# A change to a kernel

A Trainium2 kernel in raw Bass. Each change is traced through the code before it is run; then its result is given, and at the end why.

## The inputs

From the reference program:

~~~python
D_MODEL = 1024
BATCH = 1
SEQ = 256
DEPTH = 1
CHUNK = 64
EPS = 1e-6
GLA_HEADS = 4
GLA_DK = 64
GLA_DV = 128
GLA_GATE_RANK = 16
GLA_GATE_TAU = 16.0
GLA_GATE_BIAS_INIT = 2.0
ATT_HEADS = 8
ATT_DH = 64
N_BACK_CHUNKS = 8
BAND_CHUNKS = N_BACK_CHUNKS + 1
REL_CLIP = 256
MASK_VALUE = -1e30
N_EXPERTS = 32
TOP_K = 4
D_FF = D_MODEL
SWIGLU_ALPHA = 1.702
SWIGLU_LIMIT = 7.0
MOE_BLOCK = 256
GLA_QK_W = GLA_HEADS * GLA_DK
GLA_V_W = GLA_HEADS * GLA_DV
ATT_W = ATT_HEADS * ATT_DH
MIX_W = GLA_V_W + ATT_W
IN_SIZES = (GLA_QK_W, GLA_QK_W, GLA_V_W, GLA_GATE_RANK, GLA_V_W, ATT_W, ATT_W, ATT_W)
IN_W = sum(IN_SIZES)
IN_SPLITS = [int(s) for s in np.cumsum(IN_SIZES)[:-1]]
kernel_name = "hybrid_gla_bandattn_moe_block"
_drawn_inputs = setup_inputs
def setup_inputs(seed: int = 0) -> dict:
    key = jax.random.key(seed)
    ks = jax.random.split(key, 17)
    f32 = jnp.float32
    L, D = DEPTH, D_MODEL
    nrm = lambda k, shape, s: jax.random.normal(k, shape, f32) * s
    return {
        "x": nrm(ks[0], (BATCH, SEQ, D), 1.0),
        "norm1_g": 1.0 + nrm(ks[1], (L, D), 0.02),
        "w_in": nrm(ks[2], (L, D, IN_W), D ** -0.5),
        "gla_gate_up": nrm(ks[3], (L, GLA_GATE_RANK, GLA_QK_W), GLA_GATE_RANK ** -0.5),
        "gla_gate_bias": GLA_GATE_BIAS_INIT + nrm(ks[4], (L, GLA_QK_W), 0.1),
        "gla_norm_g": 1.0 + nrm(ks[5], (L, GLA_DV), 0.02),
        "q_norm_g": 1.0 + nrm(ks[6], (L, ATT_DH), 0.02),
        "k_norm_g": 1.0 + nrm(ks[7], (L, ATT_DH), 0.02),
        "rel_bias": nrm(ks[8], (L, ATT_HEADS, 2 * REL_CLIP + 1), 0.3),
        "w_out": nrm(ks[9], (L, MIX_W, D), MIX_W ** -0.5),
        "norm2_g": 1.0 + nrm(ks[10], (L, D), 0.02),
        "router_w": nrm(ks[11], (L, D, N_EXPERTS), D ** -0.5),
        "router_b": nrm(ks[12], (L, N_EXPERTS), 0.01),
        "moe_w_in": nrm(ks[13], (L, N_EXPERTS, D, 2 * D_FF), D ** -0.5),
        "moe_b_in": nrm(ks[14], (L, N_EXPERTS, 2 * D_FF), 0.01),
        "moe_w_out": nrm(ks[15], (L, N_EXPERTS, D_FF, D), D_FF ** -0.5),
        "moe_b_out": nrm(ks[16], (L, N_EXPERTS, D), 0.01),
    }
def setup_inputs(seed=0):
    import zlib
    import numpy as np
    out = dict(_drawn_inputs(seed))
    spreads = {}
    factors = {'q_norm_g': 3.012,
     'k_norm_g': 8.0,
     'moe_b_in': 8.0,
     'moe_b_out': 8.0,
     'gla_norm_g': 2.912,
     'router_b': 2.815}
    for name, (base, spread) in spreads.items():
        noise = np.random.default_rng([zlib.crc32(name.encode()), seed]).standard_normal(out[name].shape)
        drawn = base * np.exp(spread * noise) if base else spread * noise
        out[name] = __import__('jax').numpy.asarray(drawn.astype(out[name].dtype))
    for name, factor in factors.items():
        out[name] = (out[name] * factor).astype(out[name].dtype)
    return out
~~~

## The kernel

This version passes the check below. Parts that the changes do not touch are left out, as marked.

~~~python
import math
from contextlib import ExitStack
import concourse.bass as bass
from concourse import mybir
P = 128
D = 1024
S = 256
T = S // P
CHUNK = 64
NCH = S // CHUNK
KD = D // P
EPS = 1e-6
GH, GDK, GDV, GRANK, GTAU = 4, 64, 128, 16, 16.0
# ... lines 14 to 16 left out
NE, TOPK, F = 32, 4, 1024
ALPHA, LIMIT = 1.702, 7.0
SIG_LIMIT = 1.0 / (1.0 + math.exp(-ALPHA * LIMIT))
GROUP = 512
UNITS = 4
# ... lines 22 to 24 left out
PLACE = {g: i for i, g in enumerate(ORDER)}
GROUP_COL = (1552, 2064, 2576, 0, 512, 1040)
LR_COL = 1024
SLOTS = 64
ROUNDS = S // SLOTS
PAIRS = 2
EPI = 2 * PAIRS
ITERS = NE // EPI
SPARE_F = 2048
ROWS_IN, ROWS_OUT = 2, 4
# ... lines 35 to 57 left out
def build(nc, x, norm1_g, w_in, gla_gate_up, gla_gate_bias, gla_norm_g, q_norm_g, k_norm_g,
          rel_bias, w_out, norm2_g, router_w, router_b, moe_w_in, moe_b_in, moe_w_out,
          moe_b_out, out):
    with ExitStack() as ctx:
        def sb(name, shape, dt=F32):
            return ctx.enter_context(nc.sbuf_tensor(name, shape, dt))
        def sem(name):
            return ctx.enter_context(nc.semaphore(name))
        with nc.sbuf_tensor("below_area", [P, RING * CHUNK_F + T * D], F32):
            with nc.sbuf_tensor("mix_parts", [P, 15104], F32R) as mix_parts:
                mixes = mix_parts[:, :]
# ... lines 69 to 75 left out
        area = sb("area", [P, 15104])
        bias_parts = sb("bias_parts", [P, 3 * D], BF16)
        ident = sb("ident", [P, P])
        later = sb("later", [P, P])
        earlier = sb("earlier", [P, P], BF16)
# ... lines 81 to 86 left out
        slot_iota = slot_count[:, 1:]
# ... lines 88 to 93 left out
        stat = sb("stat", [P, 128])
        gates = sb("gates", [P, T, NE])
# ... lines 96 to 103 left out
        def part(base, off, *dims):
            n = 1
            for d in dims:
                n *= d
            v = base[:, off:off + n]
            if len(dims) == 1:
                return v
            names = "abc"[:len(dims)]
            return v.rearrange("p (%s) -> p %s" % (" ".join(names), " ".join(names)),
                               **{c: d for c, d in zip(names, dims)})
# ... lines 114 to 118 left out
        hT = part(area, 0, KD, S)
        mixT = hT
        proj = part(area, 2048, T, 6 * GROUP)
        proj_parts = mixes[:, 2048:2048 + T * 6 * GROUP]
        o = 8192
        gla_qT = part(area, o, 2, S)
        log_a = part(area, o + 512, T, S)
        decay_tok = part(area, o + 1024, T, S)
        k_dec = part(area, o + 1536, T, S)
        state = part(area, o + 2048, NCH, 2, S)
        x_squares = part(area, 2048, T, D)
        gla_o = part(area, o + 4096, T, GROUP)
        out_gate = part(area, o + 5120, T, GROUP)
        lrT = part(area, o + 6144, S)
        w_lr = part(area, o + 6400, KD, 32)
        gate_up = part(area, o + 4096, S)
        gate_bias = part(area, o + 4352, S)
        z = part(area, o + 4608, T, S)
        params = part(area, o + 6784, P)
        row_gains = area[32:36, o + 6656:o + 6912]
# ... lines 139 to 148 left out
        bias_staged = [part(area, o + 5632, D // 2).bitcast(BF16), part(spare, 5 * SPARE_F + D, D // 2).bitcast(BF16),
                       part(area, o + 5120, D // 2).bitcast(BF16)]
# ... lines 151 to 155 left out
        mix_high[6], mix_low[6] = part(mixes, 1024, 2, GROUP), part(mixes, o + 1024, 2, GROUP)
        mixT_high = part(mixes, 0, KD, S)
        mixT_low = part(mixes, o, KD, S)
        places = [ring[:, s, :] for s in range(RING)] + [part(area, 10240, CHUNK_F), part(area, 6144, CHUNK_F), over_acc]
        sig = part(area, 6144, 2, GROUP)
        actT = part(area, 6144, KD, P)
        lin_c = part(area, 7168, 2, GROUP)
        y_high, y_low = part(mixes, 7168, 2, GROUP), part(mixes, 8192, 2, GROUP)
        act_t = part(area, 8192, 2, GROUP)
        x1 = [part(area, at, T, GROUP) for at in (2048, 5120)]
        x1T = [part(area, at, KD, P) for at in (7168, 9216)]
# ... lines 167 to 175 stand in the diff
        route_tmp = part(area, 14976, T, NE)
        bank = [ctx.enter_context(nc.psum_tensor(f"bank{i}", [P, 512], F32)) for i in range(8)]
        g1_in, g1_turned, g1_ready = map(sem, ("g1_in", "g1_turned", "g1_ready"))
        x_in0, params_in, small_in, router_in, rel_in, bias_in = map(
            sem, ("x_in0", "params_in", "small_in", "router_in", "rel_in", "bias_in"))
        x_in = [x_in0, sem("x_in1")]
# ... lines 182 to 189 left out
        pool_step, ident_ready, consts_ready, pads_ready = map(sem, ("pool_step", "ident_ready", "consts_ready", "pads_ready"))
        bias_step, bias_placed = map(sem, ("bias_step", "bias_placed"))
        vec_step = sem("vec_step")
        sq1, root1, rstd1 = map(sem, ("sq1", "root1", "rstd1"))
        router_scaled = sem("router_scaled")
        params_turned, gains_ready = map(sem, ("params_turned", "gains_ready"))
        hT_psum, hT_written, hT_high_ready, hT_low_ready = map(
            sem, ("hT_psum", "hT_written", "hT_high_ready", "hT_low_ready"))
        w_high_ready, w_low_ready, units_used = map(sem, ("w_high_ready", "w_low_ready", "units_used"))
        proj_ready = sem("proj_ready")
        lr_psum, lr_ready, z_psum, z_ready, abs_z, log_ready = map(sem, ("lr_psum", "lr_ready", "z_psum", "z_ready", "abs_z", "log_ready"))
        qk_squared, qk_summed, qk_root, qk_normed = map(sem, ("qk_squared", "qk_summed", "qk_root", "qk_normed"))
        qkT_psum, qkT_ready = map(sem, ("qkT_psum", "qkT_ready"))
        score_psum, score_ready, max_ready, exp_ready, prob_ready = map(
            sem, ("score_psum", "score_ready", "max_ready", "exp_ready", "prob_ready"))
        glaq_psum, glaq_ready = map(sem, ("glaq_psum", "glaq_ready"))
        rev_psum, rev_exp, kdec_ready = map(sem, ("rev_psum", "rev_exp", "kdec_ready"))
        probT_psum, probT_ready, probT_dve = map(sem, ("probT_psum", "probT_ready", "probT_dve"))
        u_psum, state_ready = map(sem, ("u_psum", "state_ready"))
        att_psum, att_ready = map(sem, ("att_psum", "att_ready"))
        gate_sig, gla_psum, gla_squared, gla_summed, gla_root, gla_normed = map(
            sem, ("gate_sig", "gla_psum", "gla_squared", "gla_summed", "gla_root", "gla_normed"))
        glaT_psum, glaT_ready = map(sem, ("glaT_psum", "glaT_ready"))
        mix_psum, x1_ready, rows_used, first_pick_ready = map(sem, ("mix_psum", "x1_ready", "rows_used", "first_pick_ready"))
        sq2, root2, rstd2 = map(sem, ("sq2", "root2", "rstd2"))
        mix_high_ready, mix_low_ready, mix_units_used = map(sem, ("mix_high_ready", "mix_low_ready", "mix_units_used"))
        att_low_ready, gla_low_ready, gate_applied = map(sem, ("att_low_ready", "gla_low_ready", "gate_applied"))
        sq2_bias, logitT_psum, logitT_ready = map(sem, ("sq2_bias", "logitT_psum", "logitT_ready"))
        x1T_psum, x1T_act, x1T_dve, logit_psum, top_ready, top_expd = map(
            sem, ("x1T_psum", "x1T_act", "x1T_dve", "logit_psum", "top_ready", "top_expd"))
        mask_ready, rank_psum, count_psum, slots_ready, flags_ready = map(
            sem, ("mask_ready", "rank_psum", "count_psum", "slots_ready", "flags_ready"))
        gated_ready, bias_pick_ready = map(sem, ("gated_ready", "bias_pick_ready"))
        chunks_used, route_ready, pack_psum, pack_ready, hidden_psum = map(
            sem, ("chunks_used", "route_ready", "pack_psum", "pack_ready", "hidden_psum"))
        lin_clipped, sig_ready, gate_ready, hidden_ready = map(
            sem, ("lin_clipped", "sig_ready", "gate_ready", "hidden_ready"))
# ... lines 227 to 233 stand in the diff
        def mix_weights(u):
            pair, dh = MIX_UNITS[u]
            return w_out_half[pair // 2][:, 2 * (pair % 2):2 * (pair % 2) + 2, dh * GROUP:(dh + 1) * GROUP]
        HT_ORDER = ((0, 0), (1, 0), (0, 1), (1, 1))
        HT_SPLIT_ORDER = ((0, 0), (0, 1), (1, 0), (1, 1))
        def static(it, n):
# ... lines 240 to 244 left out
        def flag_column(quad, rnd):
            return (rnd - 1) * ITERS + quad
        def all_rounds(eng, run, last=None, more=None):
            for it in range(PLACED_ITERS):
                run(it, it, 0)
            with eng.Fori(PLACED_ITERS, ITERS - 1) as it:
                run(it, it, 0)
            run(ITERS - 1, ITERS - 1, 0)
            eng.wait_ge(flags_ready, 1)
            with eng.If(eng.value_load(flags[0:1, 24:25], min_val=0, max_val=1) != 0):
# ... lines 255 to 257 left out
                eng.reg_mov(done, ITERS)
                for rnd in range(1, ROUNDS):
                    with eng.Fori(0, ITERS) as quad:
                        col = eng.snap(quad + (rnd - 1) * ITERS)
                        flag = eng.value_load(flags[0:1, bass.ds(col, 1)], min_val=0, max_val=1)
                        with eng.If(flag != 0):
                            it = eng.snap(done, min_val=ITERS, max_val=ITERS * ROUNDS)
                            run(it, quad, rnd)
# ... lines 266 to 278 left out
        def _(sp):
# ... lines 280 to 285 left out
            def fill(buf, full, quad, c, piece=None, pieces=1):
# ... lines 287 to 333 left out
            sp.dma_start(gate_bias, bass.AP(gla_gate_bias.tensor, gla_gate_bias.offset, [[0, P], [1, S]])).then_inc(small_in, 16)
# ... lines 335 to 419 left out
            def store(n):
                dh, t = divmod(n, 2)
                cols = slice(dh * GROUP, (dh + 1) * GROUP)
                sp.dma_start(out[0, t * P:(t + 1) * P, cols], acc[:, t, cols]).then_inc(out_stored, 16)
            def store_sums(more_follows):
                for n in range(0 if more_follows else 4):
                    sp.wait_ge(comb_added, 4 * PAIRS * ITERS - 3 + n)
# ... lines 427 to 475 left out
        def _(act):
            act.dma_start(params[0:8, :], norm1_g[0].rearrange("(k p) -> k p", p=P)).then_inc(g1_in, 16)
            units = [0]
            def high_parts(count):
                for n in range(units[0], units[0] + count):
                    at, i = divmod(n, UNITS)
                    g = ORDER[at]
                    act.wait_ge(w_in_full[g] if at else w_first_full[i], 16)
# ... lines 484 to 498 left out
            def project_out(g):
                at = PLACE[g]
                act.wait_ge(units_used, UNITS * (at + 1))
                for t in range(T):
                    act.activation(proj[:, t, g * GROUP:(g + 1) * GROUP], bank[4 + 2 * (at % 2) + t][:, :],
                                   ACT.Copy, scale=stat[:, t:t + 1]).then_inc(proj_ready, 1)
# ... lines 505 to 511 left out
            def roots(g):
                act.wait_ge(qk_summed, 2 * g + 2)
                act.activation(stat[:, 32 + 16 * g:48 + 16 * g], stat[:, 64 + 16 * g:80 + 16 * g], ACT.Sqrt,
                               bias=eps[:, 0:1], scale=1.0 / ADH).then_inc(qk_root, 1)
            def turned(n):
# ... lines 517 to 519 left out
                act.activation(dst[:, 2 * (n % 2):2 * (n % 2) + 2, :],
                               bank[(2, 3, 0, 1)[n]][:, :].rearrange("p (a b) -> p a b", a=2), ACT.Copy,
                               scale=gains[:, gain:gain + 1]).then_inc(qkT_ready, 1)
# ... lines 523 to 536 left out
            def mix_high_parts(count):
                for u in range(mix_units[0], mix_units[0] + count):
                    if u >= SPLITS:
                        act.wait_ge(mix_units_used, u - SPLITS + 1)
                    act.activation(mix_high[u], mix_weights(u), ACT.Copy).then_inc(mix_high_ready, 1)
                mix_units[0] += count
            def heads_mixed(n):
                act.wait_ge(att_psum, n + 1)
                act.activation(mixT_high[:, 4 + 2 * n:6 + 2 * n, :], bank[n][:, :].rearrange("p (a b) -> p a b", a=2),
                               ACT.Copy).then_inc(att_ready, 1)
# ... lines 547 to 558 left out
            act.activation(stat[:, 2:4], stat[:, 0:2], ACT.Sqrt, bias=eps[:, 0:1], scale=1.0 / D).then_inc(root1, 1)
# ... lines 560 to 564 left out
            act.activation(lrT, bank[0][:, 0:S], ACT.Copy).then_inc(lr_ready, 1)
# ... lines 566 to 575 left out
            act.activation(bias_staged[2][0:96, :], bias_raw[0:96, :], ACT.Copy).then_inc(bias_step, 1)
# ... lines 577 to 583 left out
            act.activation(bias_staged[1][0:96, :], bias_raw[0:96, :], ACT.Copy).then_inc(bias_step, 1)
            roots(1)
            act.wait_ge(abs_z, 1)
            act.activation(k_dec, decay_tok, ACT.Exp, scale=-1.0).then_inc(abs_z, 1)
# ... lines 588 to 597 left out
            act.activation(gla_qT, bank[2][:, :].rearrange("p (a b) -> p a b", a=2), ACT.Copy,
                           scale=GDK ** -0.5).then_inc(glaq_ready, 1)
            high_parts(1)
            act.wait_ge(rev_psum, 2)
            act.activation(decay_tok, bank[4][:, :].rearrange("p (t n) -> p t n", t=T), ACT.Exp,
                           scale=1.0 / GTAU).then_inc(rev_exp, 1)
            act.activation(stat[:, 24:32], bank[5][:, 0:8], ACT.Exp, scale=1.0 / GTAU).then_inc(rev_exp, 1)
# ... lines 605 to 639 left out
            act.activation(stat[:, 120:128], stat[:, 112:120], ACT.Sqrt, bias=eps[:, 0:1], scale=1.0 / GDV)\
# ... lines 641 to 644 left out
            for n in range(2):
                act.wait_ge(glaT_psum, n + 1)
                act.activation(mixT_high[:, 2 * n:2 * n + 2, :], bank[4 + n][:, :].rearrange("p (a b) -> p a b", a=2),
                               ACT.Copy, scale=gains[:, GN:GN + 1]).then_inc(glaT_ready, 1)
            mix_high_parts(2)
            def squares_of_x1(dh, t):
                act.wait_ge(x1_ready, 2 * t + dh + 1)
                if dh and t == 0:
                    act.wait_ge(sq2, 1)
                act.activation(squares2[2 * t + dh], x1[dh][:, t, :], ACT.Square,
                               accum_out=stat[:, 32 + 2 * dh + t:33 + 2 * dh + t]).then_inc(sq2, 1)
            def x1_turned(t, half):
                act.wait_ge(x1T_psum, 2 * t + half + 1)
                act.activation(x1T[t][:, 4 * half:4 * half + 4, :],
                               bank[2 + 2 * t + half][:, :].rearrange("p (a b) -> p a b", a=4), ACT.Copy).then_inc(x1T_act, 1)
            def root_of_x1(t):
                act.wait_ge(sq2, 2 * t + 2)
                act.wait_ge(sq2_bias, t + 1)
                act.activation(stat[:, 38 + t:39 + t], stat[:, 34 + t:35 + t], ACT.Sqrt, bias=stat[:, 36 + t:37 + t],
                               scale=1.0 / D).then_inc(root2, 1)
# ... lines 665 to 674 left out
            act.activation(x1T[1][:, 6:8, :], bank[7][:, 0:256].rearrange("p (a b) -> p a b", a=2), ACT.Copy)\
                .then_inc(x1T_act, 1)
            root_of_x1(1)
            for t in range(T):
                act.wait_ge(top_ready, t + 1)
                act.activation(top_exp[:, t, :], top_val[:, t, 0:TOPK], ACT.Exp, bias=stat[:, 4 + t:5 + t])\
                    .then_inc(top_expd, 1)
            def run(it, quad, rnd):
                for a in range(PAIRS):
                    j = it * PAIRS + a
                    for hf in range(2):
                        act.wait_ge(hidden_psum, 4 * j + 2 * hf + 1)
                        act.activation(sig[:, hf, :], bank[hf][:, :], ACT.Sigmoid, scale=ALPHA)\
                            .then_inc(sig_ready, 1)
                    for hf in range(2):
                        act.wait_ge(hiddenT_psum, 2 * j + hf + 1)
                        act.activation(actT[:, 4 * hf:4 * hf + 4, :],
                                       bank[4 + hf][:, :].rearrange("p (a b) -> p a b", a=4), ACT.Copy)\
# ... lines 693 to 702 stand in the diff
            steps = [0]
            def step(ins):
                steps[0] += 1
                ins.then_inc(vec_step, 1)
                dve.wait_ge(vec_step, steps[0])
            dve.wait_ge(g1_turned, 1)
# ... lines 709 to 711 left out
            def low_parts(count):
                for n in range(units[0], units[0] + count):
                    at, i = divmod(n, UNITS)
                    g = ORDER[at]
                    dve.wait_ge(w_high_ready, n + 1)
                    dve.tensor_tensor(w_low[n % SPLITS], w_buf[g][:, 2 * i:2 * i + 2, :], w_high[n % SPLITS],
                                      ALU.subtract)\
                        .then_inc(w_low_ready, 1)
                units[0] += count
            def hT_quarter(n):
# ... lines 722 to 724 left out
                dve.tensor_tensor(hT[:, 4 * half:4 * half + 4, t * P:(t + 1) * P],
                                  bank[2 * t + half][:, :].rearrange("p (c s) -> p c s", c=4),
                                  g.to_broadcast([P, 4, P]), ALU.mult).then_inc(hT_written, 1)
            def hT_low_part(n):
                half, t = HT_SPLIT_ORDER[n]
                dve.wait_ge(hT_high_ready, n + 1)
                at = slice(4 * half, 4 * half + 4), slice(t * P, (t + 1) * P)
                dve.tensor_tensor(hT_low[:, at[0], at[1]], hT[:, at[0], at[1]], hT_high[:, at[0], at[1]],
                                  ALU.subtract).then_inc(hT_low_ready, 1)
            def sums(g):
                for t in range(T):
                    dve.wait_ge(qk_squared, 2 * g + t + 1)
                    dve.tensor_reduce(stat[:, 64 + 16 * g + 8 * t:72 + 16 * g + 8 * t],
                                      square[:, t * GROUP:(t + 1) * GROUP].rearrange("p (h d) -> p h d", h=AH),
                                      AX, ALU.add).then_inc(qk_summed, 1)
            def normalise(g):
                dve.wait_ge(qk_root, g + 1)
                r = stat[:, 32 + 16 * g:48 + 16 * g]
                step(dve.reciprocal(r, r))
                for t in range(T):
                    v = proj[:, t, g * GROUP:(g + 1) * GROUP].rearrange("p (h d) -> p h d", h=AH)
                    rs = stat[:, 32 + 16 * g + 8 * t:40 + 16 * g + 8 * t].unsqueeze(2)
                    dve.tensor_tensor(v, v, rs.to_broadcast([P, AH, ADH]), ALU.mult).then_inc(qk_normed, 1)
            def add_bias(t):
                if t == 0:
                    for b in range(2):
                        dve.wait_ge(score_psum, b + 1)
                        dve.scalar_tensor_tensor(scores[0][:, b::2, :], bank[b][:, :].rearrange("p (a k) -> p a k", a=4),
                                                 ADH ** -0.5, rel[0][:, b::2, ::-1], ALU.mult, ALU.add)\
                            .then_inc(score_ready, 1)
                else:
                    for n in range(4):
                        b, half = n % 2, n // 2
                        dve.wait_ge(score_psum, 3 + n)
                        dve.scalar_tensor_tensor(scores[1][:, 4 * half + b:4 * half + b + 3:2, :],
                                                 bank[n][:, :].rearrange("p (a k) -> p a k", a=2),
                                                 ADH ** -0.5, rel[1][:, 4 * half + b:4 * half + b + 3:2, ::-1],
                                                 ALU.mult, ALU.add).then_inc(score_ready, 1)
            def maxima(t):
# ... lines 764 to 766 left out
                dve.tensor_scalar(m, m, -1.0, None, ALU.mult).then_inc(max_ready, 1)
# ... lines 768 to 793 left out
            dve.reciprocal(stat[:, 0:2], stat[:, 2:4]).then_inc(rstd1, 1)
# ... lines 795 to 831 left out
            dve.scalar_tensor_tensor(log_a, z, 0.0, decay_tok, ALU.min, ALU.subtract).then_inc(log_ready, 1)
# ... lines 833 to 874 left out
            def heads_low(n):
                dve.wait_ge(att_ready, n + 1)
                dve.tensor_tensor(mixT_low[:, 4 + 2 * n:6 + 2 * n, :], bank[n][:, :].rearrange("p (a b) -> p a b", a=2),
                                  mixT_high[:, 4 + 2 * n:6 + 2 * n, :], ALU.subtract).then_inc(att_low_ready, 1)
            heads_low(0)
            dve.wait_ge(gate_sig, 1)
            dve.tensor_tensor(out_gate, out_gate, proj[:, :, 5 * GROUP:6 * GROUP], ALU.mult).then_inc(gate_applied, 1)
# ... lines 882 to 900 left out
            for n in range(2):
                dve.wait_ge(glaT_ready, n + 1)
                dve.scalar_tensor_tensor(mixT_low[:, 2 * n:2 * n + 2, :],
                                         bank[4 + n][:, :].rearrange("p (a b) -> p a b", a=2), gains[:, GN:GN + 1],
                                         mixT_high[:, 2 * n:2 * n + 2, :], ALU.mult, ALU.subtract).then_inc(gla_low_ready, 1)
            mix_low_parts(3)
            def residual(dh, t):
                dve.wait_ge(mix_psum, 2 * t + dh + 1)
                dve.tensor_tensor(x1[dh][:, t, :], bank[(6, 7, 0, 1)[2 * t + dh]][:, :],
                                  acc[:, t, dh * GROUP:(dh + 1) * GROUP], ALU.add).then_inc(x1_ready, 1)
# ... lines 911 to 914 left out
            def inverse_root(t):
                dve.wait_ge(root2, t + 1)
                dve.reciprocal(stat[:, t:t + 1], stat[:, 38 + t:39 + t]).then_inc(rstd2, 1)
# ... lines 918 to 934 left out
            def first_scales(t):
                dve.tensor_scalar(stat[:, 4 + t:5 + t], top_val[:, t, 0:1], -1.0, None, ALU.mult).then_inc(top_ready, 1)
# ... lines 937 to 948 left out
            def pick_biases(a, quad):
                dve.tensor_scalar(bias_pick[a], expert_diff[:, :], pair_first[:, bass.ds(quad * PAIRS + a, 1)], None,
                                  ALU.is_equal).then_inc(bias_pick_ready, 1)
# ... lines 952 to 975 left out
            def later_slots():
                for r in range(1, ROUNDS):
                    ins = dve.tensor_scalar(slot_of[:, :, r, :], slot_of[:, :, 0, :], -1.0 * SLOTS * r, None, ALU.add)
                step(ins)
            def find_rounds():
                dve.wait_ge(count_psum, 1)
                step(dve.tensor_reduce(counts[0:1, 32:40], bank[4][0:1, 64:64 + NE].rearrange("p (q e) -> p q e", e=EPI),
                                       AX, ALU.max))
                for r in range(1, ROUNDS):
                    dve.tensor_scalar(flags[0:1, flag_column(0, r):flag_column(0, r) + ITERS], counts[0:1, 32:40],
                                      float(SLOTS * r), None, ALU.is_gt)
                step(dve.tensor_reduce(counts[0:1, 40:41], counts[0:1, 32:40], AX, ALU.max))
                dve.tensor_scalar(flags[0:1, 24:25], counts[0:1, 40:41], float(SLOTS), None, ALU.is_gt)\
                    .then_inc(flags_ready, 1)
            def spread_gates():
                dve.wait_ge(top_expd, 2)
                step(dve.tensor_reduce(stat[:, 4:6], top_exp[:, :, :], AX, ALU.add))
                step(dve.reciprocal(stat[:, 4:6], stat[:, 4:6]))
                step(dve.tensor_tensor(top_exp[:, :, :], top_exp[:, :, :],
                                       stat[:, 4:6].unsqueeze(2).to_broadcast([P, T, TOPK]), ALU.mult))
                for t in range(T):
                    ins = dve.tensor_tensor(gated_hot[:, TOPK * t:TOPK * (t + 1), :], onehot[:, TOPK * t:TOPK * (t + 1), :],
                                            top_exp[:, t, :].unsqueeze(2).to_broadcast([P, TOPK, NE]), ALU.mult)
                step(ins)
                for t in range(T):
                    ins = dve.tensor_reduce(gates[:, t, :], gated_hot[:, TOPK * t:TOPK * (t + 1), :].rearrange("p k e -> p e k"),
# ... lines 1002 to 1014 stand in the diff
                ins.then_inc(gated_ready if gated else route_ready, 1)
            def packed(j, a):
                for n in range(2):
                    dve.wait_ge(pack_psum, 2 * j + n + 1)
                    g = gains[:, G2ROW + 4 * n:G2ROW + 4 * n + 4].unsqueeze(2)
                    dve.tensor_tensor(xeT[a][:, 4 * n:4 * n + 4, :], bank[6 + n][:, :].rearrange("p (c s) -> p c s", c=4),
                                      g.to_broadcast([P, 4, P]), ALU.mult).then_inc(pack_ready, 1)
            def hidden(j):
                for hf in range(2):
                    dve.wait_ge(hidden_psum, 4 * j + 2 * hf + 2)
                    dve.tensor_scalar(lin_c[:, hf, :], bank[2 + hf][:, :], 1.0 - LIMIT, 1.0 + LIMIT, ALU.max, ALU.min)\
                        .then_inc(lin_clipped, 1)
                    dve.wait_ge(sig_ready, 2 * j + hf + 1)
                    dve.wait_ge(lin_clipped, 2 * j + hf + 1)
                    dve.scalar_tensor_tensor(sig[:, hf, :], sig[:, hf, :], SIG_LIMIT, lin_c[:, hf, :], ALU.min, ALU.mult)\
                        .then_inc(gate_ready, 1)
# ... lines 1031 to 1043 stand in the diff
                    dve.wait_ge(comb_psum, 4 * j + n + 1)
                    v = acc[:, t, dh * GROUP:(dh + 1) * GROUP]
                    so_far = x1[dh][:, t, :] if static(j, 0) else v
                    dve.tensor_tensor(v, bank[4 + n][:, :], so_far, ALU.add).then_inc(comb_added, 1)
            def run(it, quad, rnd):
                j = it * PAIRS
                first = static(it, 0)
                if not first:
                    dve.wait_ge(comb_psum, 4 * j)
                    pick_biases(0, quad)
                if not first:
                    route(j, 0, quad, rnd, False)
                pick_biases(1, quad)
# ... lines 1057 to 1059 left out
                    spread_gates()
                    find_rounds()
                route(j + 1, 1, quad, rnd, False)
                route(j, 0, quad, rnd, True)
                route(j + 1, 1, quad, rnd, True)
                if not first:
# ... lines 1066 to 1079 stand in the diff
            all_rounds(dve, run, last_sums, tell_result)
        @block.tensor
        def _(pe):
            def keep_warm(count):
                for n in range(count):
                    pe.matmul(bank[7][:, 0:P], ident[:, :], ident[:, :], start=True, stop=True)
# ... lines 1086 to 1088 left out
            pe.transpose(bank[6][:, 0:KD], params[0:KD, :], ident[0:KD, 0:KD]).then_inc(g1_turned, 1)
            keep_warm(4)
            def turn_x(n):
                half, t = HT_ORDER[n]
                pe.wait_ge(x_in[t], 16)
                for k in range(4 * half, 4 * half + 4):
                    ins = pe.transpose(bank[2 * t + half][:, (k % 4) * P:(k % 4 + 1) * P],
                                       acc[:, t, k * P:(k + 1) * P], ident[:, :])
# ... lines 1097 to 1126 left out
            def project(g, between):
                at = PLACE[g]
                if at >= 2:
                    pe.wait_ge(proj_ready, 2 * (at - 1))
                for i in range(UNITS):
                    n = at * UNITS + i
# ... lines 1133 to 1212 left out
            def chunk_states():
# ... lines 1214 to 1216 left out
                for t in range(T):
                    for pr in range(2):
                        for c in range(2):
                            rows = slice(64 * c, 64 * c + 64)
# ... lines 1221 to 1225 left out
            def turn_probs(t, kt, banks):
                for h in range(AH):
                    ins = pe.transpose(bank[banks[h // 4]][:, (h % 4) * P:(h % 4 + 1) * P],
                                       scores[t][:, h, kt * P:(kt + 1) * P], ident[:, :])
# ... lines 1230 to 1266 left out
                    ins = pe.matmul(o_[:, P:S], proj[:, 1, vc:vc + ADH], probT[1][:, h, :], start=False, stop=True)
                if pr % 2:
                    ins.then_inc(att_psum, 1)
            def first_hidden_bias(n):
                pe.matmul(bank[n][:, :], bias_pick[0], bias_parts[:, n * GROUP:(n + 1) * GROUP],
                          start=True, stop=False, skip_group_check=True)
# ... lines 1273 to 1279 stand in the diff
            def mix_passes(u, t, rows):
                pair, dh = MIX_UNITS[u]
                for kk in rows:
                    k = 2 * pair + kk
                    for m, w in ((mixT_high, mix_high[u]), (mixT_high, mix_low[u]), (mixT_low, mix_high[u])):
                        ins = pe.matmul(bank[(6, 7, 0, 1)[2 * t + dh]][:, :], m[:, k, t * P:(t + 1) * P], w[:, kk, :],
# ... lines 1286 to 1298 left out
            def turn_x1(t, half):
                pe.wait_ge(x1_ready, 2 * t + half + 1)
                for k in range(4):
                    into = bank[7][:, (k - 2) * P:(k - 1) * P] if t and half and k > 1 else \
                        bank[2 + 2 * t + half][:, k * P:(k + 1) * P]
                    ins = pe.transpose(into, x1[half][:, t, k * P:(k + 1) * P], ident[:, :])
                ins.then_inc(x1T_psum, 1)
            def logits(t, half):
                for i in range(4):
                    k = 4 * half + i
                    ins = pe.matmul(bank[(6, 2)[t]][32 * i:32 * i + 32, 0:P], w_router[:, k, :], x1T[t][:, k, :],
                                    start=(half == 0), stop=(half == 1), skip_group_check=True)
# ... lines 1311 to 1316 left out
            def keep_idle_warm(count, into):
                for n in range(count):
                    pe.matmul(bank[into][:, 0:P], ident[:, :], ident[:, :], start=True, stop=True)
            def pack_first(t, columns):
                for c in columns:
                    rows, b = divmod(c, ROWS_IN)
                    at = (rows % 2) * ROWS_IN * P + b
                    ins = pe.matmul(bank[6 + c // 4][:, (c % 4) * P:(c % 4 + 1) * P],
                                    x1[rows // 2][:, t, at:at + ROWS_IN * P - 1:ROWS_IN], pick[0][:, t, :],
                                    start=(t == 0 and c % 4 == 0), stop=(t == 1), skip_group_check=True)
# ... lines 1327 to 1378 left out
            def pack(j, a, first):
# ... lines 1380 to 1382 left out
                for c in range(KD):
                    rows, b = divmod(c, ROWS_IN)
                    at = (rows % 2) * ROWS_IN * P + b
# ... lines 1386 to 1395 left out
            def row_arrived(it, c, b, count):
# ... lines 1397 to 1402 left out
                pieces = PIECES[c] if static(it, ITERS - 1) and c in PIECES else 1
# ... lines 1404 to 1418 left out
            def up(it, j, a, first):
# ... lines 1420 to 1428 left out
                for k in range(KD):
# ... lines 1430 to 1435 left out
                    for n in (0, 2, 1, 3):
                        for e in range(2):
                            f = b * 2 * F + n * GROUP
                            ins = pe.matmul(bank[n][64 * e:64 * e + 64, :], xeT[a][:, k, 64 * e:64 * e + 64],
                                            chunk(it, c + e)[:, f:f + GROUP],
                                            start=False, stop=(k == KD - 1), skip_group_check=True)
# ... lines 1442 to 1447 left out
            def turn(j, a, hf):
                pe.wait_ge(hidden_ready, 2 * j + hf + 1)
                for i in range(4):
                    ins = pe.transpose(bank[4 + hf][:, i * P:(i + 1) * P], act_t[:, hf, i::ROWS_OUT], ident[:, :])
                    if a == 1 and hf == 0 and i == 0:
                        ins.then_inc(chunks_used, 1)
                ins.then_inc(hiddenT_psum, 1)
# ... lines 1455 to 1461 stand in the diff
                if a:
                    pe.wait_ge(comb_added, 4 * j)
                for dh in range(2):
                    c0 = 2 * D + dh * GROUP
                    pe.matmul(bank[6 + dh][:, :], bias_pick[a], bias_parts[:, c0:c0 + GROUP],
                              start=True, stop=False, skip_group_check=True)
            def down(it, j, a, first):
                def slice_of(k, dh):
                    rows, b = divmod(k, ROWS_OUT)
                    c = a * JOB_CHUNKS + IN_CHUNKS + 2 * rows
                    for e in range(2):
                        f = b * D + dh * GROUP
                        ins = pe.matmul(bank[6 + dh][64 * e:64 * e + 64, :], actT[:, k, 64 * e:64 * e + 64],
                                        chunk(it, c + e)[:, f:f + GROUP], start=False, stop=(k == KD - 1),
                                        skip_group_check=True)
                        if b == ROWS_OUT - 1 and dh == 1 and (e == 0 or k < KD - 1):
# ... lines 1478 to 1480 left out
                for k in range(KD):
                    rows, b = divmod(k, ROWS_OUT)
                    if b == 0:
                        pe.wait_ge(hiddenT_ready, 2 * j + 1 + rows)
                    if k == 2:
                        turn(j, a, 1)
                    for e in range(2):
                        row_arrived(it, a * JOB_CHUNKS + IN_CHUNKS + 2 * rows + e, b, ROWS_OUT)
# ... lines 1489 to 1508 stand in the diff
                j = it * PAIRS
                if not first:
                    pack(j, 0, False)
                up(it, j, 0, first)
                pack(j + 1, 1, False)
                if not first:
# ... lines 1515 to 1547 left out
~~~

## The check

Each version is built for the chip and then run in the instruction-level simulator with its race detector on. The run must end, and the outputs must be finite and agree with the reference within bounds. A version can fail by a data race, a semaphore race, a deadlock, NaN or inf, wrong values, a read of memory that it has not written, or a refusal by the build. The simulator fills memory that was never written with NaN and refuses most reads of bytes that still belong to an earlier tile.

## Change 1, to the kernel above

~~~diff
--- before.py
+++ after.py
@@ -167,9 +167,11 @@
         logits_T = part(area, 4096, S)
         xeT = [part(area, at, KD, P) for at in (4096, 9216)]
         squares2 = [part(area, at, GROUP // 2).bitcast(BF16) for at in (14464, 14464, 14720, 4352)]
-        gather_high, gather_low = part(mixes, 14464, S), part(mixes, 14720, S)
+        gatherT = part(mixes, 14464, S)
+        slot_gate = [stat[:, 8 + i:9 + i] for i in range(PAIRS)]
+        pair_gates = [part(stat, 16 + 4 * i, T, 2) for i in range(PAIRS)]
         pick = [part(area, 3072 + 256 * i, T, P) for i in range(PAIRS)]
-        pick_gated = [part(area, 3584 + 256 * i, T, P) for i in range(PAIRS)]
+        hot_slots = [part(area, 3584 + 256 * i, T, P) for i in range(PAIRS)]
         bias_pick = [part(area, 14336 + 64 * i, 64).bitcast(BF16) for i in range(PAIRS)]
         onehot = part(area, 14464, T * TOPK, NE)
         gated_hot = part(area, 14720, T * TOPK, NE)
@@ -227,7 +229,7 @@
         hiddenT_psum, hiddenT_ready, gatherT_psum, gatherT_ready = map(
             sem, ("hiddenT_psum", "hiddenT_ready", "gatherT_psum", "gatherT_ready"))
         y_psum, y_ready, comb_psum, comb_added = map(sem, ("y_psum", "y_ready", "comb_psum", "comb_added"))
-        y_low_ready, gather_low_ready = map(sem, ("y_low_ready", "gather_low_ready"))
+        y_low_ready = sem("y_low_ready")
         G1, G2, GN, GQ, GK, G2ROW = 0, KD, 2 * KD, 2 * KD + 1, 2 * KD + 2, 2 * KD + 3
         block = ctx.enter_context(nc.Block())
         MIX_UNITS = ((2, 0), (2, 1), (3, 0), (3, 1), (0, 0), (1, 0), (0, 1), (1, 1))
@@ -693,10 +695,13 @@
                             .then_inc(hiddenT_ready, 1)
                         if hf == 0:
                             act.wait_ge(gatherT_psum, j + 1)
-                            act.activation(gather_high, bank[0][:, 0:S], ACT.Copy).then_inc(gatherT_ready, 1)
+                            act.activation(slot_gate[a], bank[0][:, S:S + 1], ACT.Copy).then_inc(gatherT_ready, 1)
+                            act.activation(gatherT, bank[0][:, 0:S], ACT.Copy).then_inc(gatherT_ready, 1)
                     for dh in range(2):
                         act.wait_ge(y_psum, 2 * j + dh + 1)
-                        act.activation(y_high[:, dh, :], bank[6 + dh][:, :], ACT.Copy).then_inc(y_ready, 1)
+                        act.wait_ge(gatherT_ready, 2 * j + 1)
+                        act.activation(y_high[:, dh, :], bank[6 + dh][:, :], ACT.Copy, scale=slot_gate[a])\
+                            .then_inc(y_ready, 1)
             all_rounds(act, run)
         @block.vector
         def _(dve):
@@ -1002,13 +1007,15 @@
                                       AX, ALU.add)
                 step(ins)
             def route(j, a, quad, rnd, gated):
+                if gated:
+                    dve.tensor_copy(pair_gates[a], gates[:, :, bass.ds(quad * EPI + 2 * a, 2)])
                 for e in range(2):
                     for t in range(T):
                         n = quad * EPI + 2 * a + e
                         at = slot_of[:, t, rnd, bass.ds(n, 1)]
                         if gated:
-                            ins = dve.tensor_scalar(pick_gated[a][:, t, e * SLOTS:(e + 1) * SLOTS], slot_iota[:, :],
-                                                    at, gates[:, t, bass.ds(n, 1)], ALU.is_equal, ALU.mult)
+                            ins = dve.tensor_scalar(hot_slots[a][:, t, e * SLOTS:(e + 1) * SLOTS], slot_iota[:, :],
+                                                    at, None, ALU.is_equal)
                         else:
                             ins = dve.tensor_scalar(pick[a][:, t, e * SLOTS:(e + 1) * SLOTS], slot_iota[:, :],
                                                     at, stat[:, t:t + 1], ALU.is_equal, ALU.mult)
@@ -1031,13 +1038,12 @@
                     dve.wait_ge(gate_ready, 2 * j + hf + 1)
                     dve.scalar_tensor_tensor(act_t[:, hf, :], bank[hf][:, :], LIMIT, sig[:, hf, :], ALU.min, ALU.mult)\
                         .then_inc(hidden_ready, 1)
-            def low_results(j):
-                dve.wait_ge(gatherT_ready, j + 1)
-                dve.tensor_tensor(gather_low, bank[0][:, 0:S], gather_high, ALU.subtract).then_inc(gather_low_ready, 1)
+            def low_results(j, a):
+                dve.wait_ge(gatherT_ready, 2 * j + 1)
                 for dh in range(2):
                     dve.wait_ge(y_ready, 2 * j + dh + 1)
-                    dve.tensor_tensor(y_low[:, dh, :], bank[6 + dh][:, :], y_high[:, dh, :], ALU.subtract)\
-                        .then_inc(y_low_ready, 1)
+                    dve.scalar_tensor_tensor(y_low[:, dh, :], bank[6 + dh][:, :], slot_gate[a], y_high[:, dh, :],
+                                             ALU.mult, ALU.subtract).then_inc(y_low_ready, 1)
             def combine(j):
                 for n in range(4):
                     dh, t = divmod(n, 2)
@@ -1066,14 +1072,14 @@
                     packed(j, 0)
                 hidden(j)
                 packed(j + 1, 1)
-                low_results(j)
+                low_results(j, 0)
                 combine(j)
                 hidden(j + 1)
                 if not static(it, ITERS - 1):
-                    low_results(j + 1)
+                    low_results(j + 1, 1)
                     combine(j + 1)
             def last_sums(more_follows):
-                low_results(PAIRS * ITERS - 1)
+                low_results(PAIRS * ITERS - 1, 1)
                 combine(PAIRS * ITERS - 1)
             def tell_result():
                 dve.drain().then_inc(result_ready, 1)
@@ -1273,7 +1279,7 @@
             def hidden_bias(j, a):
                 pe.wait_ge(bias_pick_ready, j + 1)
                 pe.wait_ge(hidden_ready, 2 * j)
-                pe.wait_ge(gather_low_ready, j)
+                pe.wait_ge(gatherT_ready, 2 * j)
                 for n in range(4):
                     pe.matmul(bank[n][:, :], bias_pick[a], bias_parts[:, n * GROUP:(n + 1) * GROUP],
                               start=True, stop=False, skip_group_check=True)
@@ -1455,7 +1461,12 @@
             def turn_gates(j, a):
                 pe.wait_ge(gated_ready, j + 1)
                 for t in range(T):
-                    ins = pe.transpose(bank[0][:, t * P:(t + 1) * P], pick_gated[a][:, t, :], ident[:, :])
+                    ins = pe.transpose(bank[0][:, t * P:(t + 1) * P], hot_slots[a][:, t, :], ident[:, :])
+                for e in range(2):
+                    of_e = slice(e * SLOTS, (e + 1) * SLOTS)
+                    for t in range(T):
+                        ins = pe.matmul(bank[0][of_e, S:S + 1], hot_slots[a][:, t, of_e], pair_gates[a][:, t, e:e + 1],
+                                        start=(t == 0), stop=(t == T - 1), skip_group_check=True)
                 ins.then_inc(gatherT_psum, 1)
             def out_bias(j, a):
                 pe.wait_ge(pack_ready, 2 * j + 4 if a == 0 else 2 * j + 2)
@@ -1489,20 +1500,17 @@
                     for dh in range(2):
                         slice_of(k, dh)
             def spread(j):
-                pe.wait_ge(gatherT_ready, j + 1)
-                pe.wait_ge(gather_low_ready, j + 1)
+                pe.wait_ge(gatherT_ready, 2 * j + 2)
                 for dh in range(2):
-                    pe.wait_ge(y_low_ready if dh else y_ready, 2 * j + 1 + dh)
+                    pe.wait_ge(y_ready, 2 * j + 1 + dh)
                     for t in range(T):
-                        tokens = slice(t * P, (t + 1) * P)
-                        ins = pe.matmul(bank[4 + 2 * dh + t][:, :], gather_high[:, tokens], y_high[:, dh, :],
+                        ins = pe.matmul(bank[4 + 2 * dh + t][:, :], gatherT[:, t * P:(t + 1) * P], y_high[:, dh, :],
                                         start=True, stop=False)
                         if dh == 0 and t == 0:
                             ins.then_inc(chunks_used, 1)
-                        pe.matmul(bank[4 + 2 * dh + t][:, :], gather_low[:, tokens], y_high[:, dh, :],
-                                  start=False, stop=False)
-                        pe.wait_ge(y_low_ready, 2 * j + 1 + dh)
-                        pe.matmul(bank[4 + 2 * dh + t][:, :], gather_high[:, tokens], y_low[:, dh, :],
+                    pe.wait_ge(y_low_ready, 2 * j + 1 + dh)
+                    for t in range(T):
+                        pe.matmul(bank[4 + 2 * dh + t][:, :], gatherT[:, t * P:(t + 1) * P], y_low[:, dh, :],
                                   start=False, stop=True).then_inc(comb_psum, 1)
             def run(it, quad, rnd):
                 first = static(it, 0)
~~~

### Trace

1. Hunks in order.
- Buffers: `gather_high`/`gather_low` (mixes 14464, 14720) become one `gatherT` (14464, 256 columns). New `slot_gate` is stat 8 and 9, and new `pair_gates` is stat 16:20 and 20:24. `pick_gated` is renamed `hot_slots` at the same addresses.
- Semaphores: `gather_low_ready` is dropped.
- ACT: two activations per job from bank 0, each incrementing `gatherT_ready`. `y_high` gains `scale=slot_gate[a]` and a wait.
- DVE `route`: a copy into `pair_gates[a]`, and `hot_slots` without the gate factor.
- DVE `low_results(j, a)`: `gather_low` is gone, and `y_low` = bank[6+dh] * gate - `y_high`. Call sites pass 0 or 1.
- PE `hidden_bias`: waits on `gatherT_ready` 2j.
- PE `turn_gates`: four added matmuls into bank 0, column 256.
- PE `spread`: new waits, `gather_low` products removed, and the high products of both t issued before the `y_low_ready` wait.

2. Is `pair_gates` complete when PE reads it? The DVE copy comes before four `tensor_scalar` instructions, the last of which increments `gated_ready`. DVE is strict FIFO, and the first three `tensor_scalar` results rely on that same last increment. PE waits `gated_ready >= j+1`. The source `gates` is written in `spread_gates`, whose last printed line is `step(ins)`, a completion wait. Shapes: `gates[:, :, ds(n,2)]` is [128,2,2] and `pair_gates[a]` is [128,2,2]. For quad 7, a=1, the index is 28+2=30, so columns 30:32 of 32 are in bounds. This closes.

3. Can the next iteration overwrite `pair_gates` or `hot_slots` while PE still reads them? For it=1, j=2, DVE first waits `comb_psum >= 8`, which covers all combines of jobs 0 and 1. Their PE reads come before those combines, because `gatherT` must exist first. This closes.

4. Are the added matmuls legal and correct? The stationary operand is `hot_slots[a][:, t, of_e]`, [128,64], and the moving operand is [128,1]. Both are fp32 in SBUF. The output is bank[0] partitions 0:64 or 64:128, column 256. `start=True` for e=0 clears written-bits of bank 0 in quadrants 0 and 1 only, and e=1 does so in quadrants 2 and 3. The Trainium skill's PSUM page says such a clear touches bits and not data, so the transposes in columns 0:256 survive. For t=1 the bit of column 256 is set, so it accumulates. The sum over tokens of onehot times gate gives the gate of each slot. An unfilled slot gets 0. The result is right.

5. Does `slot_gate` reach its readers? The first ACT copy raises `gatherT_ready` to 2j+1, and the second raises it to 2j+2. For j=0 ACT waits for 1 before scaling, and DVE `low_results(0,0)` waits for 1. For j=15 both wait for 31. ACT's own read-after-write has its wait. The fp32 [P,1] operand is legal as an activation scale and as a DVE scalar. This closes.

6. Can ACT rewrite `slot_gate[0]` for j=2 before DVE used it for j=0? ACT needs `gatherT_psum >= 3`, PE needs `gated_ready >= 3`, and DVE issues that increment after the iteration-1 wait `comb_psum >= 8`. The combines of job 0 need `y_low_ready` from the DVE reads in question. This closes.

7. Is bank 0 free for the next hidden bias? For j=1, `hidden_bias` waits `gatherT_ready >= 2`, so both ACT reads of job 0 are complete. DVE no longer reads bank 0 for the gather. The `gather_low_ready` wait therefore has a sufficient replacement. The placement of the `turn_gates` calls is left out, but the new column lies in the bank that the old transposes already wrote, at the same call.

8. Numbers: token output = onehot * (gate * y). With `y_high` the rounded gate*y and `y_low` the remainder, `gatherT` holding 0 and 1 is exact in F32R, so dropping the `gather_low` product loses nothing. The mathematics closes.

9. `spread(j)` at j=0, by hand. Waits: `gatherT_ready >= 2`. For dh=0, `y_ready >= 1`. Matmuls go to banks 4 and 5 (t=0,1). Then `y_low_ready >= 1`, and the low products go to banks 4 and 5.
For dh=1: `y_ready >= 2`, then `bank[4 + 2*dh + t]` is bank 6 for t=0 and bank 7 for t=1, both with `start=True`. Only afterwards comes `y_low_ready >= 2`.

10. Who still reads banks 6 and 7 at that time? ACT reads bank 6 and then bank 7, raising `y_ready` to 1 and then 2. So ACT is finished when PE passes `y_ready >= 2`. DVE in `low_results(0,0)` with dh=0 reads bank 6 and raises `y_low_ready` to 1. PE waited for that in the dh=0 pass, so bank 6 is free. With dh=1 DVE waits `y_ready >= 2` and reads `bank[6 + dh]`, bank 7, raising `y_low_ready` to 2.

11. Is the DVE read of bank 7 ordered before the PE write of bank 7 by something else? Both sides start from `y_ready >= 2`. PE then issues one matmul to bank 6 and next the t=1 matmul to bank 7. The DVE read's own increment is `y_low_ready` 2, and PE waits for it after that matmul. `comb_psum` runs from PE to DVE and gives no help. The old line was `pe.wait_ge(y_low_ready if dh else y_ready, 2 * j + 1 + dh)`, which asked for `y_low_ready >= 2` before any dh=1 matmul. That protection has gone. Nothing printed orders the pair.

12. Middle and last trips: at j=7 the pair is `y_ready >= 16` against `y_low_ready` 16, and at j=15 it is 32 against 32. The hazard repeats in every job, over all 128 partitions and 512 columns of bank 7. If PE writes first, DVE forms `y_low` from a combine product. The Trainium skill's PSUM page also makes simultaneous access by two engines to one bank and quadrant a collision error.

13. Other aliases, briefly: `y_high` lies on `lin_c` (7168) and `y_low` on `act_t` (8192). `combine(j)` waits for all of job j's `comb_psum` before `hidden(j+1)` writes `lin_c`, so those reads are finished. No wait forms a cycle: `gatherT_ready` comes from ACT after `turn_gates`, and DVE raises the `gated_ready` that `turn_gates` waits for before it reaches `low_results`.

14. Weighing: the added gate path is ordered, legal and numerically sound. The one fault is bank 7 in `spread` at dh=1, t=1, written by TensorE while VectorE's `y_low` read of the same bank is unordered with it. It is present from the first job on every schedule, and a race detector should meet it before any value comparison. The forecast is a data race on a PSUM bank.

Verdict before the run: it fails with a data race (chance of passing: 4 in 100).

### Result

The version failed with a data race.

~~~text
PsumBankConflict: PSUM bank conflict (core 0): PE WRITE(bank7) and the earlier DVE READ(bank7) both use PSUM bank 7, partitions 0-31, and nothing orders them: the earlier instruction is DVE instruction #188 and engine PE is only synchronized with DVE instructions through #187.
Prior Instruction I-2303 : DVE TensorScalarPtr wait:S[y_ready]>=2 out=[dt.float32r@mix_parts_set+8704:[[15104, 128], [1, 512]]] in=[dt.float32@bank7_set:[[512, 128], [1, 512]], dt.float32@stat_set+8:[[128, 128], [1, 1]], dt.float32r@mix_parts_set+7680:[[15104, 128], [1, 512]]] op0=AluOpType.mult reverse0=False op1=AluOpType.subtract reverse1=False apply_transpose=False is_tensor_scalar_addr=False is_scalar_tensor_tensor=True is_tensor_tensor_scan=False negate_second_output=False  update:S[y_low_ready]++1
Current Instruction I-4244 :  PE Matmult out=[dt.float32@bank7_set:[[512, 128], [1, 512]]] in=[dt.float32r@mix_parts_set+7680:[[15104, 128], [1, 512]], dt.float32r@mix_parts_set+14592:[[15104, 128], [1, 128]]] start_tensor_calc=True stop_tensor_calc=False tile_size=(128, 128) tile_position=(0, 0) 
~~~

## Trying a fix

Step 11 found this fault. The PE matmul I-4244 into bank 7 is `spread` at dh=1, t=1; DVE instruction #188, I-2303, is the `y_low` read that raises `y_low_ready` to 2. PE is synchronized only through #187, the bank 6 read. The repair must restore the `y_low_ready` wait for dh=1.

~~~diff
--- before.py
+++ after.py
@@ -1503,5 +1503,5 @@
                 pe.wait_ge(gatherT_ready, 2 * j + 2)
                 for dh in range(2):
-                    pe.wait_ge(y_ready, 2 * j + 1 + dh)
+                    pe.wait_ge(y_low_ready if dh else y_ready, 2 * j + 1 + dh)
                     for t in range(T):
                         ins = pe.matmul(bank[4 + 2 * dh + t][:, :], gatherT[:, t * P:(t + 1) * P], y_high[:, dh, :],
~~~

With dh=1 PE now waits for `y_low_ready` 2j+2 before it writes bank 6 or 7. DVE raises that count after its bank 7 read, and that read itself waited for `y_ready` 2j+2, so the ACT read is covered too. No cycle arises, since DVE needs nothing from `spread` there. The remaining risk is a second fault hidden by the first, such as the new column of bank 0 or the reuse of stat columns 8 to 24 by left-out lines. Chance of passing: 82 in 100.

The patched version passed the check.

The run confirms that the simulator's race detector and value checks accept the patched version, which was not run on a chip. The patch cures the fault but orders more than needed. "The repair must restore" is too strong: bank 6 was already free, so the t=0 product needs only `y_ready` 2j+2, and the `y_low_ready` wait could stand just before the t=1 matmul. "stat columns 8 to 24" is also wrong: the change uses 8, 9 and 16 to 23.

## Why change 1 failed

The deciding rule is in the Trainium skill's PSUM page: two engines on one bank and quadrant must be ordered, or `PSUM_COLLISION` and wrong data can follow. Before the change, PE asked for the second `y_low_ready` of the job before any dh=1 matmul, which covered DVE as the second reader of the bank. A chip is exposed too (not run): both instructions start from the same count, one matmul apart.

The trace in hindsight. Steps 9 to 11 decided it, and they hold: the message confirms their pair in job 0.

Step 7 left the placement of the `turn_gates` calls open because those lines are left out, and the failing run stops too early to settle it. The patched version keeps the gate path and its waits unchanged and passes, so in the simulator the point that step 7 left open closes. The collision on a chip in step 12 remains not run.

To carry over. When a wait on a PSUM bank's second reader is moved later so that matmuls can start earlier, map each matmul of the loop to its bank and check that every other engine's read of that bank in the quadrants written is ordered before the write, since the first reader's semaphore does not cover the second.
